# A change to a kernel

A Trainium2 kernel in raw Bass. Each change is traced through the code before it is run; then its result is given, and at the end why.

## The inputs

From the reference program:

~~~python
D_MODEL = 2048
BATCH = 1
SEQ = 256
DEPTH = 2
HEAD_DIM = 128
ATTN_HEADS = 12
ATTN_WIDTH = ATTN_HEADS * HEAD_DIM
DILATION_PATTERNS = ((128, 1), (512, 4), (2048, 16))
ATTN_BLOCK = 128
CONV_WIDTH = 1536
CONV_KERNEL = 3
RET_HEADS = 12
RET_HEAD_DIM = 128
RET_WIDTH = RET_HEADS * RET_HEAD_DIM
RET_CHUNK = 128
ROPE_BASE = 10000.0
NORM_EPS = 1e-6
IN_WIDTHS = (ATTN_WIDTH, ATTN_WIDTH, ATTN_WIDTH, ATTN_WIDTH,
             CONV_WIDTH, CONV_WIDTH, CONV_WIDTH, CONV_WIDTH,
             RET_WIDTH, RET_WIDTH, RET_WIDTH, RET_WIDTH,
             D_MODEL, D_MODEL, D_MODEL)
N_IN = sum(IN_WIDTHS)
kernel_name = "hybrid_dilated_conv_retention_gated_merge"
_drawn_inputs = setup_inputs
def setup_inputs(seed: int = 0) -> dict:
    key = jax.random.key(seed)
    ks = jax.random.split(key, 11)
    f32 = jnp.float32
    x = jax.random.normal(ks[0], (BATCH, SEQ, D_MODEL), f32)
    pre_norm_g = 1.0 + 0.1 * jax.random.normal(ks[1], (DEPTH, D_MODEL), f32)
    post_norm_g = 1.0 + 0.1 * jax.random.normal(ks[2], (DEPTH, D_MODEL), f32)
    w_in = jax.random.normal(ks[3], (DEPTH, D_MODEL, N_IN), f32) * (D_MODEL ** -0.5)
    conv_w = jax.random.normal(ks[4], (DEPTH, CONV_KERNEL, CONV_WIDTH), f32) * (CONV_KERNEL ** -0.5)
    conv_b = 0.02 * jax.random.normal(ks[5], (DEPTH, CONV_WIDTH), f32)
    w_branch_a = jax.random.normal(ks[6], (DEPTH, ATTN_WIDTH, D_MODEL), f32) * (ATTN_WIDTH ** -0.5)
    w_branch_c = jax.random.normal(ks[7], (DEPTH, CONV_WIDTH, D_MODEL), f32) * (CONV_WIDTH ** -0.5)
    w_branch_r = jax.random.normal(ks[8], (DEPTH, RET_WIDTH, D_MODEL), f32) * (RET_WIDTH ** -0.5)
    w_out = jax.random.normal(ks[9], (DEPTH, D_MODEL, D_MODEL), f32) * (D_MODEL ** -0.5)
    return {"x": x, "pre_norm_g": pre_norm_g, "post_norm_g": post_norm_g, "w_in": w_in,
            "conv_w": conv_w, "conv_b": conv_b, "w_branch_a": w_branch_a,
            "w_branch_c": w_branch_c, "w_branch_r": w_branch_r, "w_out": w_out}
def setup_inputs(seed=0):
    import zlib
    import numpy as np
    out = dict(_drawn_inputs(seed))
    spreads = {}
    factors = {'conv_b': 3.398}
    for name, (base, spread) in spreads.items():
        noise = np.random.default_rng([zlib.crc32(name.encode()), seed]).standard_normal(out[name].shape)
        drawn = base * np.exp(spread * noise) if base else spread * noise
        out[name] = __import__('jax').numpy.asarray(drawn.astype(out[name].dtype))
    for name, factor in factors.items():
        out[name] = (out[name] * factor).astype(out[name].dtype)
    return out
~~~

## The kernel

This version passes the check below. Parts that the changes do not touch are left out, as marked.

~~~python
import math
from contextlib import ExitStack
import numpy as np
import concourse.bass as bass
from concourse import mybir
F32 = mybir.dt.float32
F32R = mybir.dt.float32r
ALU = mybir.AluOpType
ACT = mybir.ActivationFunctionType
AX_X = mybir.AxisListType.X
P = 128
DEPTH = 2
D_MODEL = 2048
SEQ = 256
TILES = SEQ // P
WIDTH = 1536
HEADS = WIDTH // P
DILATIONS = ((128, 1), (512, 4), (2048, 16))
ROPE_BASE = 10000.0
EPS = 1e-6
COLS = 512
HPB = COLS // P
GROUPS = WIDTH // COLS
OUT_BLOCKS = D_MODEL // COLS
KT = D_MODEL // P
KT_MIX = WIDTH // P
CHUNK = 4
HALF = 2
RAW_SLOTS = 5
SPLIT_SLOTS = 4
SIDE_BANKS = 4
MIXERS = ("attention", "conv", "retention")
SECTION = {"attention": {"q": 0, "k": 1, "v": 2, "z": 3},
           "conv": {"u": 4, "b": 5, "c": 6, "z": 7},
           "retention": {"q": 8, "k": 9, "v": 10, "z": 11}}
ROLES = {"attention": "vqkz", "conv": "bzuc", "retention": "vqkz"}
GATES_AT = 12 * GROUPS
X_STEPS = TILES * KT // HPB
MERGE_TURNED = 2
PLAIN_TAIL = tuple(("gate", j) for j in range(OUT_BLOCKS)) + tuple(("branch", j) for j in range(OUT_BLOCKS))
TAIL = {"attention": PLAIN_TAIL, "conv": PLAIN_TAIL, "retention": PLAIN_TAIL}
PAIRED_GATES = {"attention": (2,), "conv": (2,), "retention": (2,)}
CONST_PARTS = (("ident", P), ("log_count", 3 * P), ("causal", 3 * P), ("cos", TILES * 64),
               ("sin", TILES * 64), ("neg_sin", TILES * 64), ("gamma_q", TILES * HEADS),
               ("gamma_v", TILES * HEADS))
CONST_AT, CONST_COLS = {}, 0
# ... lines 47 to 49 left out
PARAM_COLS = KT + 4 * KT_MIX
# ... lines 51 to 57 left out
        for kind, j in TAIL[mixer]:
# ... lines 59 to 65 left out
BLOCKS = layer_blocks()
NBLOCKS = len(BLOCKS)
PER_BLOCK_GROUP = len(ROLES["attention"])
MIXER_BLOCKS = PER_BLOCK_GROUP * GROUPS + 2 * OUT_BLOCKS
BLOCK_NO = {b[3]: n for n, b in enumerate(BLOCKS)}
def gate_block(mixer, j):
    return BLOCK_NO["gate", mixer, "", j]
def branch_block(mixer, j):
    return BLOCK_NO["branch", mixer, "", j]
def first_block(mixer, g):
    return MIXER_BLOCKS * MIXERS.index(mixer) + PER_BLOCK_GROUP * g
PAIRS = sorted([gate_block(m, j) for m in MIXERS for j in PAIRED_GATES[m]]
               + [first_block("conv", g) + 2 for g in range(GROUPS)])
GATE_PAIRS = [n for n in PAIRS if BLOCKS[n][3][0] == "gate"]
PAIR_OF = {n + i: n for n in PAIRS for i in range(2)}
PRODUCTS = {"p1": ((0, 0), None), "q5": ((0, 0), (1, 0)), "p6": ((0, 0), (1, 1)), "p7": ((1, 0), (1, 1)),
            "q3": ((1, 1), None), "p2": ((0, 1), None), "q4": ((0, 0), (0, 1))}
PAIR_ORDER = ("p1", 0, "q5", 0, "p6", 0, "p7", 0, "q3", 1, "p2", 1, "q4", 1, 1)
PAIR_CHUNK_ORDER = ((0, 0), (1, 0), (0, 2), (1, 1), (0, 3), (1, 2), (0, 1), (1, 3))
SUM_AFTER = {"q5": "p1", "p6": "q5", "p7": "p6", "q4": "p2"}
def layer_units():
    units, n = [], 0
    while n < NBLOCKS:
        if n in PAIRS:
            at = [2 * CHUNK, 2 * CHUNK]
            for step in PAIR_ORDER:
                if step in PRODUCTS:
                    units += [(step, n, part) for part in range(CHUNK // HALF)]
                else:
                    units.append(("half", n + step, at[step]))
                    at[step] += HALF
            n += 2
        else:
            units += [("half", n, k) for k in range(0, BLOCKS[n][2], HALF)]
            n += 1
    return units
UNITS = layer_units()
HALVES = len(UNITS)
def touches(n, unit):
    kind, m, _at = unit
    return m == n if kind == "half" else n in (m, m + 1)
FIRST_HALF = [min(h for h, u in enumerate(UNITS) if touches(n, u)) for n in range(NBLOCKS)] + [HALVES]
LAST_HALF = [max(h for h, u in enumerate(UNITS) if touches(n, u)) for n in range(NBLOCKS)]
UNIT_AT = {u: h for h, u in enumerate(UNITS)}
FIRST_NORMAL = [min(h for h, u in enumerate(UNITS) if u[:2] == ("half", n)) for n in range(NBLOCKS)]
PAIRED = 2
PAIR_CHUNKS = PAIRED * KT // CHUNK
CROSSED = PAIRED * CHUNK // HALF
FINE = 3
def place(l, h):
    if l > 0 or h >= PAIR_CHUNKS * CHUNK // HALF:
        return UNITS[h]
    i, part = (h % PAIRED, h // PAIRED) if h < CROSSED else divmod(h, CHUNK // HALF)
    return "half", i % PAIRED, CHUNK * (i // PAIRED) + HALF * part
def layer_chunks():
    chunks, n = [], 0
    while n < NBLOCKS:
        if n in PAIRS:
            chunks += [(n + i, c) for i, c in PAIR_CHUNK_ORDER]
            n += 2
        else:
            chunks += [(n, c) for c in range(BLOCKS[n][2] // CHUNK)]
            n += 1
    return chunks
CHUNK_LIST = layer_chunks()
CHUNKS = len(CHUNK_LIST)
PAIRED_LIST = [(i % PAIRED, i // PAIRED) for i in range(PAIR_CHUNKS)] + CHUNK_LIST[PAIR_CHUNKS:]
def chunk_list(l):
    return CHUNK_LIST if l else PAIRED_LIST
def chunk_and_part(l, h):
    kind, n, at = place(l, h)
    if kind == "half":
        return chunk_list(l).index((n, at // CHUNK)), at % CHUNK // HALF
    (i, c), _added = PRODUCTS[kind]
    return CHUNK_LIST.index((n + i, c)), at
def last_use():
    uses = {}
    for l in range(DEPTH):
        for h in range(HALVES):
            i, _part = chunk_and_part(l, h)
            uses[l, i] = h
            kind, n, at = place(l, h)
            if kind in PRODUCTS and PRODUCTS[kind][1] is not None and at == 0:
                i, c = PRODUCTS[kind][1]
                uses[l, CHUNK_LIST.index((n + i, c))] = h
    return uses
LAST_USE = last_use()
def raw_slots():
    free_at, held, out = [None] * RAW_SLOTS, [0] * RAW_SLOTS, {}
    for l in range(DEPTH):
        for i in range(CHUNKS):
            s = min(range(RAW_SLOTS), key=lambda s: (free_at[s] is not None, free_at[s] or (0, 0), s))
            out[l, i] = s, held[s], free_at[s]
            free_at[s] = l, LAST_USE[l, i]
            held[s] += 1
    return out
SLOT_OF = raw_slots()
AHEAD = SPLIT_SLOTS
def split_before(j):
    return [0] if j == 0 else [2 * j - 1, 2 * j]
X_HALVES = 2 * OUT_BLOCKS - 1
EARLY = SPLIT_SLOTS
LAST = NBLOCKS - 1
X_ORDER = ((0, 0), (0, 1), (1, 0), (1, 1), (0, 2), (1, 2), (0, 3), (1, 3))
XT_PARTS = ((0, 1), (1, 2)) + tuple((k, k + HALF) for k in range(HALF, KT, HALF))
XT_BEHIND = {2: 1, 3: 2}
PIECES = 3
WARM = 4
assert NBLOCKS % 2 == 0
B = KT // HALF
SQ = 32
QUADS = P // SQ
TURNS = ((0, 3), (3, 6), (6, 9), (9, 12), (12, 14), (14, 16))
STARTS = [0]
for _kind, _n, _at in UNITS:
    STARTS.append(STARTS[-1] + (1 if _kind in PRODUCTS else TILES))
def unit_after(n, at):
    return next(h for h in range(HALVES) if STARTS[h] >= STARTS[FIRST_HALF[n]] + TILES * at)
def due(table, offset=0):
    out = {}
    for mixer, whats in table.items():
        for g in range(GROUPS):
            for what, at in whats:
                out.setdefault(unit_after(first_block(mixer, g), at) + offset, []).append((what, mixer, g))
    return out
def pieces(what, at):
    return [(what + str(i), at + i) for i in range(len(TURNS))]
PE_DUE = due({
# ... lines 194 to 196 left out
ACT_DUE = due({
# ... lines 198 to 203 left out
DVE_DUE = due({
# ... lines 205 to 210 left out
EVICT_DUE = {LAST_HALF[n] + AHEAD: n for n in range(NBLOCKS - 1)}
VALUES_LATE = 4
for _n in [first_block("attention", g) for g in range(1, GROUPS)]:
    EVICT_DUE[LAST_HALF[_n] + AHEAD + VALUES_LATE] = EVICT_DUE.pop(LAST_HALF[_n] + AHEAD)
SQUARES_FROM = B + 3
X_AFTER = {5: (0, 1), 6: (2, 3)}
EVICT_DUE[SQUARES_FROM + OUT_BLOCKS + 2] = EVICT_DUE.pop(LAST_HALF[0] + AHEAD)
MERGE_AT = [LAST_HALF[branch_block("retention", j)] + 1 for j in range(OUT_BLOCKS)]
MERGE_DUE = {MERGE_AT[j] + 2: j for j in range(MERGE_TURNED, OUT_BLOCKS)}
MERGE_DRAIN_DUE = {h + AHEAD: j for h, j in MERGE_DUE.items()}
MERGE_TURN_DUE = {MERGE_AT[j] + i + AHEAD: (j, i) for j in range(MERGE_TURNED) for i in range(len(TURNS))}
MERGE_LEAD_DUE = {MERGE_AT[j] + len(TURNS) + AHEAD: j for j in range(MERGE_TURNED)}
MERGE_TRAIL_DUE = {h + 1: j for h, j in MERGE_LEAD_DUE.items()}
RESIDUAL_DUE = FIRST_HALF[BLOCK_NO["out", "", "", 0]] + AHEAD + 1
def side_list():
    steps = [("x", t, j) for t, j in X_ORDER]
    for h, (kind, n, at) in enumerate(UNITS):
        if kind in ("p1", "q5") and at == 0:
            steps.append(("pair", kind, n))
        for what, mixer, g in PE_DUE.get(h, []):
            steps += [(what, mixer, g, i) for i in range(HPB if what == "scores" else HPB // 2)]
        if h in MERGE_DUE:
            steps += [("merge", MERGE_DUE[h], t) for t in range(TILES)]
    return steps
SIDE_LIST = side_list()
SIDE_STEPS = len(SIDE_LIST)
STEP = {key: m for m, key in enumerate(SIDE_LIST)}
READY_STEPS = [sum(key[0] != "pair" for key in SIDE_LIST[:m]) for m in range(SIDE_STEPS + 1)]
FORMS = {"p6": 0, "q3": 1, "p7": 2, "q5": 3}
FORM_STEPS = ("whole", "sums", "lead", "trail")
FORMS_FROM = 2 * B
PAIR_COPY_DUE = {UNIT_AT[kind, n, 1] + AHEAD: (kind, n) for n in PAIRS for kind in ("p1", "p6", "p7")}
PAIR_REST_DUE = {UNIT_AT[kind, n, 1] + AHEAD + 1: (kind, n) for n in PAIRS for kind in ("p6", "p7")}
SUM_DUE = {UNIT_AT[before, n, 1]: (kind, n) for n in PAIRS for kind, before in SUM_AFTER.items()}
def build(nc, x, xT, w_in, w_attention, w_conv, w_retention, w_out, post_g, params, consts, out):
    weights = {
        "w_in": w_in.rearrange("l (k p) n -> p (l k) n", p=P),
        "attention": w_attention.rearrange("l (k p) n -> p (l k) n", p=P),
        "conv": w_conv.rearrange("l (k p) n -> p (l k) n", p=P),
        "retention": w_retention.rearrange("l (k p) n -> p (l k) n", p=P),
        "w_out": w_out.rearrange("l (k p) n -> p (l k) n", p=P),
    }
    bounce = {what: nc.dram_tensor(f"bounce_{what}", (P, TILES * COLS), F32).ap() for what in ("q", "k", "z")}
    x_rows = x.rearrange("(t p) d -> p t d", p=P)
    out_rows = out.rearrange("(t p) d -> p t d", p=P)
    with ExitStack() as ctx:
        def sb(name, shape, dt=F32):
            return ctx.enter_context(nc.sbuf_tensor(name, shape, dt))
        def sem(name):
            return ctx.enter_context(nc.semaphore(name))
        raw = sb("raw", [P, RAW_SLOTS, CHUNK * COLS])
# ... lines 262 to 269 left out
        vq_sb = sb("vq_sb", [P, 2, TILES, COLS])
        v_sb, q_sb = vq_sb[:, 0], vq_sb[:, 1]
        post_gain = vq_sb[:, :, :, :].rearrange("p a t c -> p (a t c)")
# ... lines 273 to 285 left out
        ps = [ctx.enter_context(nc.psum_tensor(f"ps{i}", [P, COLS], F32)) for i in range(8)]
        def const(name):
            a, b = CONST_AT[name]
            return cst[:, a:b]
# ... lines 290 to 295 left out
        def pre_gain(l, k):
            return par_all[:, l * PARAM_COLS + k:l * PARAM_COLS + k + 1]
        def tap(l, i, ch):
            at = l * PARAM_COLS + KT + i * KT_MIX + ch
            return par_all[:, at:at + 1]
        def conv_bias(l, ch):
            return tap(l, 3, ch)
        x_ssq, x_sum, x_rstd, x_sq = stat[:, 56:64], stat[:, 0:2], stat[:, 2:4], stat[:, 4:6]
# ... lines 304 to 306 left out
        o_ssq, o_rstd = stat[:, 40:48], stat[:, 48:56]
# ... lines 308 to 329 left out
        post_gain_in = sem("post_gain_in")
# ... lines 331 to 357 left out
        o_ssq_ready = sem("o_ssq_ready")
        o_mean = sem("o_mean")
        o_pow = sem("o_pow")
        o_rstd_ready = sem("o_rstd_ready")
        ret_gated = sem("ret_gated")
        out_lead = sem("out_lead")
        merged_ready = sem("merged_ready")
        merged_turned = sem("merged_turned")
        merged_trail = sem("merged_trail")
        y_squared = sem("y_squared")
        y_sum_ready = sem("y_sum_ready")
        y_rstd_ready = sem("y_rstd_ready")
        residual_out = sem("residual_out")
        output_out = sem("output_out")
        summed = sem("summed")
        form_summed = sem("form_summed")
        form_lead = sem("form_lead")
        form_trail = sem("form_trail")
        pair_copied = sem("pair_copied")
        pair_rest = sem("pair_rest")
        gate_ready = sem("gate_ready")
        sp_passed = sem("sp_passed")
        pool_passed = sem("pool_passed")
        def chunk_landed(l, i):
            slot, before, _free = SLOT_OF[l, i]
            return raw_in[slot], 16 * (before + 1)
        def split_done(l, h):
            return trail_ready, l * HALVES + h + 1
        def done_half(l, h):
            return half_done, l * HALVES + (SPLIT_SLOTS + h + 1)
        def done_block(l, n):
            if l == 0 and n < PAIRED:
                return done_half(l, max(h for h in range(FIRST_HALF[PAIRED]) if place(l, h)[1] == n))
            return done_half(l, LAST_HALF[n])
        def done_product(l, kind, n):
            return done_half(l, UNIT_AT[kind, n, CHUNK // HALF - 1])
        def moved_out(l, n):
            return evicted[n % 2], l * (TILES * NBLOCKS // 2) + TILES * (n // 2 + 2)
        def bank_free(l, n):
            return evicted[n % 2], l * (TILES * NBLOCKS // 2) + TILES * (n // 2 + 1)
        def step_no(l, m):
            return l * SIDE_STEPS + m - X_STEPS
        def bank_no(l, m):
            return step_no(l, m) % SIDE_BANKS
        def step_ready(l, m):
            return side_ready, l * READY_STEPS[SIDE_STEPS] + READY_STEPS[m] - X_STEPS + 1
        def step_drained(l, m):
            return drained[bank_no(l, m)], step_no(l, m) // SIDE_BANKS + 2
        def side_bank_free(l, m):
            return drained[bank_no(l, m)], step_no(l, m) // SIDE_BANKS + 1
        def x_no(t, j):
            return X_ORDER.index((t, j))
        def x_added(l, t, j):
            return x_new[j], (l - 1) * TILES + t + 1
        def y_in_place(l, t, j):
            n = LAST - OUT_BLOCKS + 1 + j
            return evicted[n % 2], l * (TILES * NBLOCKS // 2) + TILES * (n // 2 + 1) + t + 1
        def count(semaphore, per_layer):
            return lambda l, n: (semaphore, l * per_layer + n)
# ... lines 417 to 421 left out
        def turned(l, what, mixer, g):
            if what == "probs":
                return probs_turned, len(TURNS) * (l * GROUPS + g + 1)
            if what == "prod":
                return prod_turned, l * GROUPS + g + 1
            if what == "z":
                return z_turned, l * 3 * GROUPS + group_no[mixer, g] + 1
            i = GROUPS * (mixer == "retention") + g
            return {"q": q_turned, "k": k_turned}[what], l * 2 * GROUPS + i + 1
        def trips(l, what, mixer, g):
            if what == "k":
                return l * 2 * GROUPS + GROUPS * (mixer == "retention") + g + 1
            return l * 3 * GROUPS + group_no[mixer, g] + 1
        def pair_no(l, n):
            return l * len(PAIRS) + PAIRS.index(n)
        def gate_sigmoids(l, n):
            return gate_ready, TILES * (2 * (l * len(GATE_PAIRS) + GATE_PAIRS.index(PAIR_OF[n])) + n - PAIR_OF[n] + 1)
        def pair_tile(n, i, t):
            kind, _mixer, _role, j = BLOCKS[n][3]
            if kind == "gate":
                return gates[:, t, COLS * (j + i):COLS * (j + i + 1)]
            return quads((v_sb, q_sb)[i], t)
        def in_order(n, ap):
            return ap if BLOCKS[n][3][0] == "gate" else cut(ap)
        def merge_step(j, t):
            return STEP["merge", j, t]
        def lead_no(mixer, g, t):
            return TILES * group_no[mixer, g] + t + 1
        def merge_lead_no(j, t):
            return TILES * 3 * GROUPS + TILES * j + t + 1
        def bank(n, t):
            return ps[2 * (n % 2) + t]
        def side(l, m):
            return ps[4 + bank_no(l, m)]
        def tok(t):
            return slice(t * P, (t + 1) * P)
        def head(h):
            return slice(h * P, (h + 1) * P)
        def out_source(mixer, t):
            return heads4(work2[:, t, :]) if mixer == "conv" else zT(mixer)[:, :, tok(t)]
        def zT(mixer):
            return qT if mixer == "conv" else kT
        def by_quad(tile):
            return tile.rearrange("p t c -> p (t c)").rearrange("p (j t h a) -> p j t h a", j=QUADS, t=TILES, h=HPB)
        def quads(tile, t):
            return by_quad(tile)[:, :, t]
        def head_quads(tile, t, h):
            return by_quad(tile)[:, :, t, h]
        def cut(ap):
            return ap.rearrange("p (h j a) -> p j h a", h=HPB, j=QUADS)
        def cut_head(ap):
            return ap.rearrange("p (j a) -> p j a", j=QUADS)
        def heads4(ap):
            return ap.rearrange("p (h c) -> p h c", h=HPB)
        block = ctx.enter_context(nc.Block())
        @block.sync
        def _(sp):
            def xT_load(part):
                a, b = XT_PARTS[part]
                if part in XT_BEHIND:
                    sp.wait_ge(xT_in[XT_BEHIND[part]], 16)
                sp.dma_start(xT_sb[:, a:b, :], xT[:, a:b, :]).then_inc(xT_in[part], 16)
            def raw_load(l, name, tiles, col, c, a, b, i, done):
                sp.dma_start(
                    raw[:, SLOT_OF[l, i][0], a * COLS:b * COLS].rearrange("p (k n) -> p k n", k=b - a),
                    weights[name][:, l * tiles + c * CHUNK + a:l * tiles + c * CHUNK + b, col:col + COLS],
                ).then_inc(done, 16)
            for l in range(DEPTH):
                for i, (n, c) in enumerate(chunk_list(l)):
# ... lines 491 to 514 left out
                    if free_at is not None:
                        sp.wait_ge(*split_done(*free_at))
                    elif i >= PIECES + 1:
                        sp.wait_ge(*split_done(0, PIECES - 1))
                    sp.sem_inc(sp_passed, 1)
                    raw_load(l, name, tiles, col, c, 0, CHUNK, i, raw_in[slot])
# ... lines 521 to 528 left out
                        sp.wait_ge(*x_added(DEPTH, t, j))
                        sp.dma_start(out_rows[:, t, cols], gates[:, t, cols]).then_inc(output_out, 16)
            sp.wait_ge(output_out, 16 * TILES * OUT_BLOCKS)
        @block.gpsimd
        def _(pool):
            def wait(semaphore, value):
                pool.wait_ge(semaphore, value)
                pool.sem_inc(pool_passed, 1)
            def rstd(src, mean_sem, mean_value, dst, width, n):
                pool.tensor_scalar(dst, src, 1.0 / width, EPS, ALU.mult, ALU.add).then_inc(mean_sem, 1)
                pool.wait_ge(mean_sem, mean_value)
                return pool.tensor_tensor(dst, dst, exponent[:, 0:n], ALU.pow)
            pool.memset(exponent[:, :], -0.5).then_inc(zeroed, 1)
            for t in range(TILES):
                pool.memset(y_ssq[t][:, OUT_BLOCKS:], EPS).then_inc(zeroed, 1)
            pool.wait_ge(zeroed, 1 + TILES)
            pool.wait_ge(half_done, SPLIT_SLOTS + 6)
            pool.dma_start(cst[:, :], consts).then_inc(tables_in, 16)
            for l in range(DEPTH):
                for j in range(OUT_BLOCKS if l else 0):
                    cols = slice(COLS * j, COLS * (j + 1))
                    wait(*x_added(l, TILES - 1, j))
                    pool.dma_start(out_rows[:, :, cols], gates[:, :, cols]).then_inc(residual_out, 16)
                wait(x_sum_ready, l + 1)
                rstd(x_sum, x_mean, l + 1, x_rstd, D_MODEL, 2).then_inc(x_pow, 1)
                pool.wait_ge(x_pow, l + 1)
                pool.tensor_tensor(x_sq, x_rstd, x_rstd, ALU.mult).then_inc(x_rstd_ready, 1)
                for g in range(GROUPS):
                    wait(o_ssq_ready, l * GROUPS + (g + 1))
                    rstd(o_ssq, o_mean, l * GROUPS + (g + 1), o_rstd, P, 8).then_inc(o_pow, 1)
                    pool.wait_ge(o_pow, l * GROUPS + (g + 1))
                    by_tile = o_rstd.rearrange("p (h t) -> p h t", t=TILES)
                    pool.tensor_tensor(by_tile, by_tile, x_rstd.unsqueeze(1).to_broadcast((P, HPB, TILES)),
                                       ALU.mult).then_inc(o_rstd_ready, 1)
                pool.dma_start(post_gain, post_g[l:l + 1, :].to_broadcast((P, D_MODEL))).then_inc(post_gain_in, 16)
                for t in range(TILES):
                    wait(y_sum_ready, TILES * l + t + 1)
                    pool.tensor_tensor(y_rstd[:, t:t + 1], y_sum[:, t:t + 1], exponent[:, 0:1],
                                       ALU.pow).then_inc(y_rstd_ready, 1)
            pool.wait_ge(residual_out, 16 * OUT_BLOCKS * (DEPTH - 1))
        @block.tensor
        def _(pe):
            def transposes(l, m, sources):
                pe.wait_ge(*side_bank_free(l, m))
                for i, s in enumerate(sources):
                    last = pe.transpose(side(l, m)[:, head(i)], s, ident)
                last.then_inc(side_ready, 1)
            def side_steps(l, what, mixer, g):
# ... lines 577 to 591 left out
                elif what == "values":
# ... lines 593 to 599 left out
                    for i in range(HPB // 2):
# ... lines 601 to 609 left out
                        last.then_inc(side_ready, 1)
            def wait_stationary(l, n, k, tiles):
                kind, mixer, _role, j = BLOCKS[n][3]
                if n == 0 and l == 0:
# ... lines 614 to 617 left out
                elif kind == "branch" and j == 0 and k == 0:
                    done = TILES * GROUPS * (MIXERS.index(mixer) + 1)
                    pe.wait_ge(out_trail, l * (TILES * GROUPS * len(MIXERS)) + done)
                elif kind == "out" and j == 0 and k % HPB == 0 and k // HPB < MERGE_TURNED:
                    pe.wait_ge(merged_trail, TILES * (MERGE_TURNED * l + k // HPB + 1))
                elif kind == "out" and j == 0 and k % HPB == 0:
                    for t in range(TILES):
                        pe.wait_ge(*step_drained(l, merge_step(k // HPB, t)))
            def product(l, h, what, n, part):
                slot = (l * HALVES + h) % SPLIT_SLOTS
                p_step, q_step, again = STEP["pair", "p1", n], STEP["pair", "q5", n], False
                if part == 0:
# ... lines 630 to 634 left out
                    elif what in ("p6", "p7"):
                        pe.wait_ge(pair_copied, 2 * pair_no(l, n) + 1 + (what == "p7"))
                    elif what == "q3":
                        pe.wait_ge(*bank_free(l, n + 1))
                pe.wait_ge(*split_done(l, h))
                if what in ("p1", "p6", "p7"):
                    acc, again = side(l, p_step), what != "p1"
# ... lines 642 to 659 left out
                last.then_inc(half_done, 1)
            def multiply(l, h, tiles=(0, 1), amid=None):
                what, n, k0 = place(l, h)
                if what in PRODUCTS:
# ... lines 664 to 669 left out
                begun = n in PAIR_OF and n != PAIR_OF[n]
                wait_stationary(l, n, k0, tiles)
                if first and not begun and tiles[0] == 0:
                    pe.wait_ge(*bank_free(l, n))
                if l == 0 and h < FINE:
                    pe.wait_ge(first_trail, h + 1)
                else:
                    pe.wait_ge(*split_done(l, h))
                for i in range(HALF):
                    if l == 0 and (n == 0 or h < FINE) and i > 0:
                        if n == 0:
                            wait_stationary(l, n, k0 + i, tiles)
                        pe.wait_ge(*split_done(l, h))
                    k = k0 + i
                    wl = w_lead[:, slot, i * COLS:(i + 1) * COLS]
# ... lines 685 to 698 left out
            def x_step(l, t, j):
                pe.wait_ge(*x_added(l, t, j))
                transposes(l, x_no(t, j), [gates[:, t, head(HPB * j + i)] for i in range(HPB)])
# ... lines 702 to 734 left out
                x_step(l + 1, 1, 1)
                for h, (t, j) in enumerate(X_ORDER[EARLY:]):
                    multiply(l + 1, h, (1,))
                    x_step(l + 1, t, j)
        @block.scalar
        def _(act):
            def split_lead(l, h):
                what, n, _at = place(l, h)
                i, part = chunk_and_part(l, h)
                part = part * HALF * COLS
                if l == 0 and part == 0 and 0 < i < PIECES:
                    act.wait_ge(lead_half_in[i], 16)
                elif what in SUM_AFTER and part == 0:
                    act.wait_ge(summed, len(SUM_AFTER) * pair_no(l, n) + list(SUM_AFTER).index(what) + 1)
                elif part == 0 or (l == 0 and i < PIECES):
                    act.wait_ge(*chunk_landed(l, i))
                act.wait_ge(half_done, l * HALVES + (h + 1))
                if l == 0 and h < FINE:
                    for k in range(HALF):
                        cols = slice(k * COLS, (k + 1) * COLS)
                        act.activation(w_lead[:, h, cols], raw[:, i, part + k * COLS:part + (k + 1) * COLS],
                                       ACT.Copy).then_inc(lead_ready if k == HALF - 1 else first_lead, 1)
                    return
                act.activation(w_lead[:, (l * HALVES + h) % SPLIT_SLOTS, :], raw[:, SLOT_OF[l, i][0], part:part + HALF * COLS],
                               ACT.Copy).then_inc(lead_ready, 1)
            def evict(l, n):
# ... lines 761 to 763 left out
                if kind == "mix":
                    copy_to = {("attention", "v"): v_sb, ("attention", "q"): q_sb, ("attention", "k"): k_sb,
                               ("conv", "b"): k_sb}.get((mixer, role))
                    if copy_to is not None:
                        act.wait_ge(*done_block(l, n))
                        before = {("attention", "v"): j - 1}.get((mixer, role), -1)
                        if before >= 0:
                            act.wait_ge(*step_ready(l, STEP["values", "attention", before, HPB // 2 - 1]))
                        for t in range(TILES):
                            if role in "qkub":
# ... lines 774 to 776 left out
                            else:
                                act.activation(copy_to[:, t, :], bank(n, t)[:, :], ACT.Copy,
                                               scale=x_rstd[:, t:t + 1]).then_inc(evicted[n % 2], 1)
                    elif role == "z":
                        act.wait_ge(*done_block(l, n))
                        for t in range(TILES):
                            act.activation(quads(z_sb, t), cut(bank(n, t)[:, :]), ACT.Sigmoid,
                                           scale=x_rstd[:, t:t + 1]).then_inc(sig_ready, 1)
                elif kind == "gate" and n in PAIR_OF:
                    act.wait_ge(*moved_out(l, n))
                    for t in range(TILES):
                        cols = slice(COLS * j, COLS * (j + 1))
                        act.activation(gates[:, t, cols], gates[:, t, cols], ACT.Sigmoid,
                                       scale=x_rstd[:, t:t + 1]).then_inc(gate_ready, 1)
                elif kind == "gate":
                    act.wait_ge(*done_block(l, n))
# ... lines 793 to 795 left out
                    for t in range(TILES):
                        act.activation(gates[:, t, COLS * j:COLS * (j + 1)], bank(n, t)[:, :],
                                       ACT.Sigmoid, scale=x_rstd[:, t:t + 1]).then_inc(evicted[n % 2], 1)
                elif kind == "out":
                    act.wait_ge(*done_block(l, n))
                    for t in range(TILES):
                        square_y(l, n, t)
            def pair_copy(l, what, n):
# ... lines 804 to 810 left out
                elif what == "p1" and MIXERS.index(mixer) == 1:
                    for before in range(j, j + 2):
                        act.wait_ge(*moved_out(l, branch_block(MIXERS[0], before)))
                elif what == "p1" and mixer == MIXERS[0] and j == 0 and l > 0:
                    act.wait_ge(residual_out, l * (16 * OUT_BLOCKS))
# ... lines 816 to 823 left out
            def form_lead_of(l):
                act.wait_ge(form_summed, 5 * (l + 1))
                for t in range(TILES):
                    act.activation(sh_lead[:, 2 * t:2 * t + 2], forms[:, 2 * t:2 * t + 2], ACT.Copy).then_inc(form_lead, 1)
            def square_y(l, n, t):
                j = BLOCKS[n][3][3]
                act.activation(z_sb[:, t, :], bank(n, t)[:, :], ACT.Square, scale=D_MODEL ** -0.5,
                               accum_out=y_ssq[t][:, j:j + 1]).then_inc(y_squared, 1)
            def lead_of_step(l, s, dst):
                act.wait_ge(*step_ready(l, s))
                act.activation(dst, heads4(side(l, s)[:, :]), ACT.Copy).then_inc(out_lead, 1)
            def send_away(l, what, mixer, g):
# ... lines 836 to 844 left out
                elif mixer == "retention":
                    act.wait_ge(*rotated_tiles(l, TILES * (2 * g + "qk".index(what) + 1)))
                elif what == "prod":
                    act.wait_ge(conv_joined, l * (TILES * GROUPS) + TILES * (g + 1))
# ... lines 849 to 852 left out
            def bring_back(l, what, mixer, g):
                tile = {"q": q_sb, "prod": q_sb, "k": k_sb, "z": z_sb}[what].rearrange("p t c -> p (t c)")
                to = "q" if what == "prod" else what
                act.wait_ge(away[to], 16 * trips(l, to, mixer, g))
                rows = bounce[to].rearrange("(i b) (j c) -> j b i c", i=QUADS, j=QUADS)
                for j in range(QUADS):
                    act.dma_start(tile[SQ * j:SQ * (j + 1), :].rearrange("b (i c) -> b i c", i=QUADS),
                                  rows[j]).then_inc(back[to], 16)
# ... lines 861 to 887 left out
            def x_lead_of(l, t, j):
                m = x_no(t, j)
                act.wait_ge(*step_ready(l, m))
                for i in range(HPB):
                    k = HPB * j + i
                    last = act.activation(hT_lead[:, k, tok(t)], side(l, m)[:, head(i)], ACT.Copy,
                                          scale=pre_gain(l, k))
                last.then_inc(x_lead, 1)
            def xT_lead_of(k):
                for part, (a, _b) in enumerate(XT_PARTS):
                    if k == a:
                        act.wait_ge(xT_in[part], 16)
                act.activation(hT_lead[:, k, :], xT_sb[:, k, :], ACT.Copy,
                               scale=pre_gain(0, k)).then_inc(xT_lead, 1)
# ... lines 902 to 905 left out
            for l in range(DEPTH):
# ... lines 907 to 932 left out
                for h in range(X_HALVES if l else 1, HALVES + AHEAD):
# ... lines 934 to 967 left out
                    if h in MERGE_LEAD_DUE:
                        j = MERGE_LEAD_DUE[h]
                        act.wait_ge(merged_turned, len(TURNS) * (MERGE_TURNED * l + j + 1))
                        for t in range(TILES):
                            act.activation(hT_lead[:, HPB * j:HPB * (j + 1), tok(t)], (kT, qT)[j % 2][:, :, tok(t)],
# ... lines 973 to 986 left out
        def _(dve):
            def split_trail(l, h):
# ... lines 989 to 991 left out
                if l == 0 and h < FINE:
# ... lines 993 to 1001 left out
                    return
                dve.wait_ge(lead_ready, l * HALVES + (h + 1))
                dve.tensor_tensor(w_trail[:, s, :], raw[:, SLOT_OF[l, i][0], part:part + HALF * COLS],
                                  w_lead[:, s, :].bitcast(F32), ALU.subtract).then_inc(trail_ready, 1)
            def chunk_sum(l, what, n):
                into, added = [CHUNK_LIST.index((n + i, c)) for i, c in PRODUCTS[what]]
                dst = raw[:, SLOT_OF[l, into][0], :]
                dve.wait_ge(*split_done(l, UNIT_AT[SUM_AFTER[what], n, CHUNK // HALF - 1]))
                dve.wait_ge(*chunk_landed(l, into))
                dve.wait_ge(*chunk_landed(l, added))
                dve.tensor_tensor(dst, dst, raw[:, SLOT_OF[l, added][0], :], ALU.add).then_inc(summed, 1)
            def pair_rest_of(l, what, n):
                p_step, q_step = STEP["pair", "p1", n], STEP["pair", "q5", n]
                i, t = {"p6": (1, 0), "p7": (0, 1)}[what]
                if what == "p6":
                    dve.wait_ge(*done_product(l, "q5", n))
                    dve.wait_ge(pair_copied, 2 * pair_no(l, n) + 2)
                else:
                    dve.wait_ge(*step_drained(l, p_step))
# ... lines 1021 to 1026 left out
            def form_work(l, what):
                f11, f12, f21, f22 = [forms[:, f] for f in range(len(FORMS))]
                if what == "whole":
                    for t in range(TILES):
                        k = slice(0, 2 * CHUNK)
                        dve.tensor_tensor(forms[:, 2 * t:2 * t + 2].rearrange("p f k s -> p (f k) s"),
                                          hT_lead[:, k, tok(t)].bitcast(F32), hT_trail[:, k, tok(t)].bitcast(F32),
                                          ALU.add).then_inc(form_summed, 1)
                elif what == "sums":
                    dve.wait_ge(form_summed, 5 * l + 2)
# ... lines 1037 to 1040 left out
                    dve.wait_ge(form_summed, 5 * l + 4)
                    dve.tensor_tensor(f12, f12, f11, ALU.add).then_inc(form_summed, 1)
                elif what == "trail":
                    for t in range(TILES):
# ... lines 1045 to 1047 left out
            def rotate(l, n, g, role):
                dst = q_sb if role == "q" else k_sb
                dve.wait_ge(*done_block(l, n))
                for t in range(TILES):
                    src = bank(n, t)[:, :].rearrange("p (h s f) -> p h s f", h=HPB, s=2)
                    sin_part = work2[:, 1, :].rearrange("p (h s f) -> p h s f", h=HPB, s=2)
                    if t > 0:
                        dve.wait_ge(*rotated_tiles(l, TILES * (2 * g + "qk".index(role)) + t))
                    for s in range(2):
                        table = rope["neg_sin" if s == 0 else "sin"][:, t, :]
# ... lines 1058 to 1127 left out
            def gain_y(l, n, t):
                j = BLOCKS[n][3][3]
                cols = slice(COLS * j, COLS * (j + 1))
                dve.tensor_tensor(merged[:, t, cols], bank(n, t)[:, :], post_gain[:, cols],
                                  ALU.mult).then_inc(evicted[n % 2], 1)
            def mean_y(l, t):
                dve.wait_ge(y_squared, l * (TILES * OUT_BLOCKS) + TILES * (OUT_BLOCKS - 1) + t + 1)
                dve.tensor_reduce(y_sum[:, t:t + 1], y_ssq[t], AX_X, ALU.add).then_inc(y_sum_ready, 1)
            def trail_of_step(l, s, lead_count, lead, dst):
                dve.wait_ge(*lead_steps(l, lead_count))
                dve.tensor_tensor(dst, heads4(side(l, s)[:, :]), lead.bitcast(F32),
                                  ALU.subtract).then_inc(drained[bank_no(l, s)], 1)
# ... lines 1140 to 1240 left out
            def square_of(ap, row, col, inner):
                rows = ap[SQ * row:SQ * (row + 1)].rearrange("p a (b x) -> p a b x", b=inner)
                return rows[:, :, :, SQ * col:SQ * (col + 1)]
# ... lines 1244 to 1274 left out
            def x_trail_of(l, t, j):
                m = x_no(t, j)
                dve.wait_ge(x_lead, (l - 1) * X_STEPS + (m + 1))
                for i in range(HPB):
                    k = HPB * j + i
                    last = dve.scalar_tensor_tensor(hT_trail[:, k, tok(t)], side(l, m)[:, head(i)],
                                                    pre_gain(l, k), hT_lead[:, k, tok(t)].bitcast(F32),
                                                    ALU.mult, ALU.subtract)
                last.then_inc(drained[bank_no(l, m)], 1)
# ... lines 1284 to 1291 left out
            def xT_trail_of(k):
                dve.wait_ge(xT_lead, k + 1)
                dve.scalar_tensor_tensor(hT_trail[:, k, :], xT_sb[:, k, :], pre_gain(0, k),
                                         hT_lead[:, k, :].bitcast(F32), ALU.mult, ALU.subtract).then_inc(xT_trail, 1)
            def add_y(l, t, j):
                cols = slice(COLS * j, COLS * (j + 1))
                dve.wait_ge(y_rstd_ready, TILES * l + t + 1)
                dve.wait_ge(residual_in[j], 16 * (l + 2))
                dve.wait_ge(*y_in_place(l, t, j))
                dve.scalar_tensor_tensor(gates[:, t, cols], merged[:, t, cols], y_rstd[:, t:t + 1],
                                         gates[:, t, cols], ALU.mult, ALU.add).then_inc(x_new[j], 1)
# ... lines 1303 to 1405 left out
    by_tile = lambda a: a.reshape(TILES, P, -1).transpose(1, 0, 2).reshape(P, -1)
# ... lines 1407 to 1413 left out
def kernel(x, pre_norm_g, post_norm_g, w_in, conv_w, conv_b, w_branch_a, w_branch_c, w_branch_r, w_out):
    import concourse.bacc as bacc
    from concourse.bass_utils import run_bass_kernel_spmd
    def by_channel(a):
        a = np.asarray(a)
        return a.reshape(DEPTH, -1, P).transpose(2, 0, 1)
# ... lines 1420 to 1430 left out
    aps = [nc.dram_tensor(k, v.shape, mybir.dt.from_np(v.dtype), kind="ExternalInput").ap()
           for k, v in arrays.items()]
    out = nc.dram_tensor("out", (SEQ, D_MODEL), F32, kind="ExternalOutput").ap()
# ... lines 1434 to 1437 left out
~~~

## The check

Each version is built for the chip and then run in the instruction-level simulator with its race detector on. The run must end, and the outputs must be finite and agree with the reference within bounds. A version can fail by a data race, a semaphore race, a deadlock, NaN or inf, wrong values, a read of memory that it has not written, or a refusal by the build. The simulator fills memory that was never written with NaN and refuses most reads of bytes that still belong to an earlier tile.

## Change 1, to the kernel above

~~~diff
--- before.py
+++ after.py
@@ -78,11 +78,12 @@
                + [first_block("conv", g) + 2 for g in range(GROUPS)])
 GATE_PAIRS = [n for n in PAIRS if BLOCKS[n][3][0] == "gate"]
 PAIR_OF = {n + i: n for n in PAIRS for i in range(2)}
-PRODUCTS = {"p1": ((0, 0), None), "q5": ((0, 0), (1, 0)), "p6": ((0, 0), (1, 1)), "p7": ((1, 0), (1, 1)),
+PRODUCTS = {"p1": ((0, 0), None), "q5": ((0, 0), (1, 0)), "p6": ((0, 0), (1, 1)), "p7": ((1, 1), (1, 0)),
             "q3": ((1, 1), None), "p2": ((0, 1), None), "q4": ((0, 0), (0, 1))}
-PAIR_ORDER = ("p1", 0, "q5", 0, "p6", 0, "p7", 0, "q3", 1, "p2", 1, "q4", 1, 1)
-PAIR_CHUNK_ORDER = ((0, 0), (1, 0), (0, 2), (1, 1), (0, 3), (1, 2), (0, 1), (1, 3))
-SUM_AFTER = {"q5": "p1", "p6": "q5", "p7": "p6", "q4": "p2"}
+SUMMED_BY_DVE, SUMMED_BY_DMA = ("p6", "q4"), ("q5", "p7")
+PAIR_ORDER = ("p1", "q3", 0, 0, 0, 0, "q5", "p2", "p6", 1, 1, "q4", "p7", 1, 1)
+PAIR_CHUNK_ORDER = ((0, 0), (1, 1), (0, 2), (0, 3), (0, 1), (1, 2), (1, 3))
+SUM_AFTER = {"q5": "p1", "p6": "q5", "q4": "p6", "p7": "q5"}
 def layer_units():
     units, n = [], 0
     while n < NBLOCKS:
@@ -145,7 +146,7 @@
             i, _part = chunk_and_part(l, h)
             uses[l, i] = h
             kind, n, at = place(l, h)
-            if kind in PRODUCTS and PRODUCTS[kind][1] is not None and at == 0:
+            if kind in SUMMED_BY_DVE and at == 0:
                 i, c = PRODUCTS[kind][1]
                 uses[l, CHUNK_LIST.index((n + i, c))] = h
     return uses
@@ -241,7 +242,9 @@
 FORMS_FROM = 2 * B
 PAIR_COPY_DUE = {UNIT_AT[kind, n, 1] + AHEAD: (kind, n) for n in PAIRS for kind in ("p1", "p6", "p7")}
 PAIR_REST_DUE = {UNIT_AT[kind, n, 1] + AHEAD + 1: (kind, n) for n in PAIRS for kind in ("p6", "p7")}
-SUM_DUE = {UNIT_AT[before, n, 1]: (kind, n) for n in PAIRS for kind, before in SUM_AFTER.items()}
+SUM_DUE = {UNIT_AT[SUM_AFTER[kind], n, 1]: (kind, n) for n in PAIRS for kind in SUMMED_BY_DVE}
+TRANSFER_DUE = {UNIT_AT[SUM_AFTER[kind], n, 1]: (kind, n) for n in PAIRS for kind in SUMMED_BY_DMA}
+NORM_DUE = {h: g for h, dues in DVE_DUE.items() for what, _mixer, g in dues if what == "norm"}
 def build(nc, x, xT, w_in, w_attention, w_conv, w_retention, w_out, post_g, params, consts, out):
     weights = {
         "w_in": w_in.rearrange("l (k p) n -> p (l k) n", p=P),
@@ -370,6 +373,7 @@
         residual_out = sem("residual_out")
         output_out = sem("output_out")
         summed = sem("summed")
+        sum_in = sem("sum_in")
         form_summed = sem("form_summed")
         form_lead = sem("form_lead")
         form_trail = sem("form_trail")
@@ -432,6 +436,10 @@
             if what == "k":
                 return l * 2 * GROUPS + GROUPS * (mixer == "retention") + g + 1
             return l * 3 * GROUPS + group_no[mixer, g] + 1
+        def sum_made(l, kind, n):
+            return summed, len(SUMMED_BY_DVE) * pair_no(l, n) + SUMMED_BY_DVE.index(kind) + 1
+        def sum_landed(l, kind, n):
+            return sum_in, 16 * (len(SUMMED_BY_DMA) * pair_no(l, n) + SUMMED_BY_DMA.index(kind) + 1)
         def pair_no(l, n):
             return l * len(PAIRS) + PAIRS.index(n)
         def gate_sigmoids(l, n):
@@ -538,6 +546,18 @@
                 pool.tensor_scalar(dst, src, 1.0 / width, EPS, ALU.mult, ALU.add).then_inc(mean_sem, 1)
                 pool.wait_ge(mean_sem, mean_value)
                 return pool.tensor_tensor(dst, dst, exponent[:, 0:n], ALU.pow)
+            def transfer_sum(l, what, n):
+                (i, c), (added, row) = PRODUCTS[what]
+                name, col, tiles, _what = BLOCKS[n + added]
+                slot = SLOT_OF[l, CHUNK_LIST.index((n + i, c))][0]
+                if what == "q5":
+                    wait(*split_done(l, UNIT_AT["p1", n, CHUNK // HALF - 1]))
+                else:
+                    wait(*split_done(l, UNIT_AT["q3", n, CHUNK // HALF - 1]))
+                    wait(*sum_made(l, "p6", n))
+                at = l * tiles + row * CHUNK
+                pool.dma_start(raw[:, slot, :].rearrange("p (k n) -> p k n", k=CHUNK),
+                               weights[name][:, at:at + CHUNK, col:col + COLS], accum_op=ALU.add).then_inc(sum_in, 16)
             pool.memset(exponent[:, :], -0.5).then_inc(zeroed, 1)
             for t in range(TILES):
                 pool.memset(y_ssq[t][:, OUT_BLOCKS:], EPS).then_inc(zeroed, 1)
@@ -553,14 +573,19 @@
                 rstd(x_sum, x_mean, l + 1, x_rstd, D_MODEL, 2).then_inc(x_pow, 1)
                 pool.wait_ge(x_pow, l + 1)
                 pool.tensor_tensor(x_sq, x_rstd, x_rstd, ALU.mult).then_inc(x_rstd_ready, 1)
-                for g in range(GROUPS):
-                    wait(o_ssq_ready, l * GROUPS + (g + 1))
-                    rstd(o_ssq, o_mean, l * GROUPS + (g + 1), o_rstd, P, 8).then_inc(o_pow, 1)
-                    pool.wait_ge(o_pow, l * GROUPS + (g + 1))
-                    by_tile = o_rstd.rearrange("p (h t) -> p h t", t=TILES)
-                    pool.tensor_tensor(by_tile, by_tile, x_rstd.unsqueeze(1).to_broadcast((P, HPB, TILES)),
-                                       ALU.mult).then_inc(o_rstd_ready, 1)
-                pool.dma_start(post_gain, post_g[l:l + 1, :].to_broadcast((P, D_MODEL))).then_inc(post_gain_in, 16)
+                for h in range(HALVES):
+                    if h in TRANSFER_DUE:
+                        transfer_sum(l, *TRANSFER_DUE[h])
+                    if h in NORM_DUE:
+                        g = NORM_DUE[h]
+                        wait(o_ssq_ready, l * GROUPS + (g + 1))
+                        rstd(o_ssq, o_mean, l * GROUPS + (g + 1), o_rstd, P, 8).then_inc(o_pow, 1)
+                        pool.wait_ge(o_pow, l * GROUPS + (g + 1))
+                        by_tile = o_rstd.rearrange("p (h t) -> p h t", t=TILES)
+                        pool.tensor_tensor(by_tile, by_tile, x_rstd.unsqueeze(1).to_broadcast((P, HPB, TILES)),
+                                           ALU.mult).then_inc(o_rstd_ready, 1)
+                        if g == GROUPS - 1:
+                            pool.dma_start(post_gain, post_g[l:l + 1, :].to_broadcast((P, D_MODEL))).then_inc(post_gain_in, 16)
                 for t in range(TILES):
                     wait(y_sum_ready, TILES * l + t + 1)
                     pool.tensor_tensor(y_rstd[:, t:t + 1], y_sum[:, t:t + 1], exponent[:, 0:1],
@@ -744,8 +769,10 @@
                 part = part * HALF * COLS
                 if l == 0 and part == 0 and 0 < i < PIECES:
                     act.wait_ge(lead_half_in[i], 16)
-                elif what in SUM_AFTER and part == 0:
-                    act.wait_ge(summed, len(SUM_AFTER) * pair_no(l, n) + list(SUM_AFTER).index(what) + 1)
+                elif what in SUMMED_BY_DVE and part == 0:
+                    act.wait_ge(*sum_made(l, what, n))
+                elif what in SUMMED_BY_DMA and part == 0:
+                    act.wait_ge(*sum_landed(l, what, n))
                 elif part == 0 or (l == 0 and i < PIECES):
                     act.wait_ge(*chunk_landed(l, i))
                 act.wait_ge(half_done, l * HALVES + (h + 1))
~~~

### Trace

1. The hunks in order.
 - `PRODUCTS["p7"]` becomes `((1, 1), (1, 0))`. New tuples `SUMMED_BY_DVE` and `SUMMED_BY_DMA`; new `PAIR_ORDER`, `PAIR_CHUNK_ORDER` (seven chunks, no (1, 0)) and `SUM_AFTER`.
 - `last_use`: only the products summed on the vector engine extend the added chunk's life.
 - `SUM_DUE` is narrowed; `TRANSFER_DUE` and `NORM_DUE` are added.
 - New semaphore `sum_in`, with helpers `sum_made` and `sum_landed`.
 - `transfer_sum` on the pool queue: an accumulating DMA into a `raw` slot.
 - The pool's `g` loop becomes an `h` loop with transfers and norms interleaved.
 - `split_lead` waits on `summed` or `sum_in`.

2. The unit order of one pair, offsets from its first unit. Old: p1 0-1, half 2, q5 3-4, half 5, p6 6-7, half 8, p7 9-10, half 11, q3 12-13, half 14, p2 15-16, half 17, q4 18-19, halves 20, 21. New: p1 0-1, q3 2-3, halves of n 4-7, q5 8-9, p2 10-11, p6 12-13, halves 14-15, q4 16-17, p7 18-19, halves 20-21. Both make 22 units. The halves of n run k = 8, 10, 12, 14, which is chunks 2 and 3; so do those of n + 1. K coverage closes.

3. Are the operands algebraically the same? Slot (0,0) holds B00 for p1. q5's transfer adds (1,0), p6 adds (1,1) and q4 adds (0,1). The old order built the same sums in that slot. p7 was (1,0) plus (1,1), now (1,1) plus (1,0). q3 reads (1,1) at 2-3, before p7 changes it. Values close.

4. Which lookup could miss the removed chunk? `chunk_and_part` uses only the first member of each product: (0,0), (1,1), (0,1), all in the list. `last_use` looks up the second member for p6 (1,1) and q4 (0,1) only. `transfer_sum` addresses (1,0) in DRAM through `BLOCKS[n + added]` with `row * CHUNK` = 0. The lookups close.

5. Can a `raw` slot be reloaded too soon? (0,1) is read by q4's sum; `uses` marks q4 part 0 (offset 16), whose trail follows the `sum_made` wait of `split_lead`. (1,1) ends at p7 part 1 (19), (0,0) at q4 part 1 (17). Each reload waits `split_done(*free_at)`. Long-lived chunks are (0,0), (1,1) and (0,1), leaving two slots to stream (0,2), (0,3), (1,2), (1,3). The loads go in list order and their frees precede the consumers needing them. Slots close.

6. Is the accumulating DMA legal and ordered? `pool.dma_start(..., accum_op=ALU.add)` is on the pool queue, and the Trainium skill, on DMA bandwidth and descriptors, allows accumulate only there and warns that nothing holds the bytes between its read and its write. q5's transfer waits split_done of p1 part 1, after the load landed and both p1 reads finished. p7's waits q3's splits and `sum_made(l, "p6", n)`, the last other reader of (1,1). `split_lead` waits for the full multiple of 16 before reading. The p6 sum waits q5's trail, hence the landed transfer. Memory ordering closes for `raw`; dtype is F32 on both sides.

7. Can `sum_in` be met by the wrong transfer? q5 waits 16·(2·pair + 1), p7 16·(2·pair + 2). p7's DMA issues only after p6's sum, which follows q5's landing. The next pair's q5 follows that pair's p1 split, behind p7's on the same ordered split stream. One transfer is in flight at a time. `summed` counts p6 as 1 and q4 as 2, and `SUM_DUE` puts p6 at offset 9 and q4 at 13, in that order. Semaphore counting closes.

8. Does the pool's loop block itself? p7's transfer is keyed at offset 9, as is the p6 sum on the vector queue. Norms keep g order, and the gain DMA still follows g = 2. A norm sharing offset 9 would make the pool wait for a p6 sum that could sit behind that norm on the vector queue. DVE_DUE's table is left out, so no collision is shown.

9. Side banks. The p1 bank `side(l, p_step)` is held from p1 to p7's copy: formerly offsets 0 to 10, now 0 to 19. `side_bank_free` makes step m + 4 wait for step m's drain. Four or more other side steps issued between p1 and p7 would stop the tensor queue before p7 itself. p1 and q5 are two of the `SIDE_LIST` steps; others come from `PE_DUE`, partly left out. Exposure grows, without a shown count.

10. Drain timing of p7. `PAIR_COPY_DUE` is `UNIT_AT[kind, n, 1] + AHEAD`: p7 moves from 10 + 4 = 14 to 19 + 4 = 23. `PAIR_REST_DUE` moves from 15 to 24. Meanwhile `EVICT_DUE` is `LAST_HALF[n] + AHEAD`. `touches` counts every product for both blocks, so `LAST_HALF[n]` is 19 in both orders (q4 before, p7 now), and the eviction of n is due at 23.

11. What does that reverse? Before, copy 14, rest 15, evict 23. Now the copy and the eviction of n share 23, and the rest comes at 24, after the eviction. The rest of p7 names `{"p6": (1, 0), "p7": (0, 1)}`, so tile (0, 1), which is block n, row tile 1; that is a tile that the eviction of n must finish. `pair_rest_of` waits `step_drained(l, p_step)` on the vector queue.

12. Which waits tie them? The printed ACT `evict` waits `moved_out(l, n)` for a paired gate before its sigmoid, so some eviction moves bank n into the gates tile first. The semaphore `pair_rest` exists, and the Trainium skill's Vector engine page says program order does not make a same-engine read-after-write safe. A vector eviction that waits for this pair's p7 rest would then wait at 23 for an increment issued by its own queue at 24. The ACT sigmoid at 23 could likewise stand before the p7 copy. Without such a wait, the eviction would act on tile (0, 1) before its p7 contribution is settled. The vector body and loop order (`side_work`, `pair_rest_of`, parts of `evict`) are left out, so the exact form is not printed.

13. Other tensor waits: p6 waits `pair_copied` at 2·pair + 1 from p1's copy (due 5), well before 12; p7 waits +2 from p6's copy (due 17), before 18 is reached on the tensor queue. q3 waits `bank_free(l, n + 1)` ten units earlier than before. The previous odd block's eviction is due at its `LAST_HALF` + AHEAD, offset about 3. ACT and the vector engine run four units ahead of the tensor engine, so that is met without a cycle.

14. Weighing. The transfers, slots and counters hold. The unaltered drain schedule does not fit the new order: p7's rest falls one turn after the eviction that finishes the same tile, and the side bank is held about twice as long. Either most naturally ends as a queue waiting for work behind it; a data race or wrong sum is the alternative where no wait links them. The forecast is a deadlock, with moderate confidence because the joining lines are not printed.

Verdict before the run: it deadlocks (chance of passing: 40 in 100).

### Result

The version failed with a data race.

~~~text
RaceCondition: Single-core race (core 0)
READ(vq_sb) without proper synchronization with prior op WRITE(vq_sb) which is DVE instruction #380, but this READ is only synchronized with DVE instructions through #375.
Prior Instruction I-19336 : DVE TensorTensor out=[dt.float32@vq_sb_set+128:[[2048, 128], [256, 4], [1, 128]]] in=[dt.float32@ps1_set:[[512, 128], [32, 4], [128, 4], [1, 32]], dt.float32@vq_sb_set+128:[[2048, 128], [256, 4], [1, 128]]] op=AluOpType.add  update:S[evicted0]++1
Current Instruction I-19340 : DVE TensorTensor wait:S[drained0]>=7 out=[dt.float32@vq_sb_set+1152:[[2048, 128], [256, 4], [1, 128]]] in=[dt.float32@ps5_set:[[512, 128], [32, 4], [128, 4], [1, 32]], dt.float32@vq_sb_set+128:[[2048, 128], [256, 4], [1, 128]]] op=AluOpType.subtract  update:S[drained1]++1
~~~

## Trying a fix

Step 11 found it: `vq_sb+128` is tile (0, 1); I-19336, the turn-23 eviction from `ps1`, adds into it, then I-19340, p7's turn-24 rest, reads it. The new `PAIR_ORDER`, with `PAIR_REST_DUE` left as it is, is at fault: p7's rest must precede both evictions.

~~~diff
--- before.py
+++ after.py
@@ -82,5 +82,5 @@
             "q3": ((1, 1), None), "p2": ((0, 1), None), "q4": ((0, 0), (0, 1))}
 SUMMED_BY_DVE, SUMMED_BY_DMA = ("p6", "q4"), ("q5", "p7")
-PAIR_ORDER = ("p1", "q3", 0, 0, 0, 0, "q5", "p2", "p6", 1, 1, "q4", "p7", 1, 1)
+PAIR_ORDER = ("p1", "q3", 0, 0, 0, 0, "q5", "p6", "p2", "p7", 1, 1, "q4", 1, 1)
 PAIR_CHUNK_ORDER = ((0, 0), (1, 1), (0, 2), (0, 3), (0, 1), (1, 2), (1, 3))
 SUM_AFTER = {"q5": "p1", "p6": "q5", "q4": "p6", "p7": "q5"}
~~~

p7 takes units 14 and 15, so its copy falls at 19 and its rest at 20, before the evictions at 23 and 25. q4 ends at 19, keeping block n's eviction due. p6 at 10 still follows its sum at 9, and p7's wait for p6's copy at 15 closes no printed cycle. The five slots still suffice. Left-out queue bodies and a norm meeting p7's transfer remain the risks; passing is likelier than not. Chance of passing: 70 in 100.

The patched version passed the check.

The run confirms that moving p7 ahead of block n's eviction cures the fault (it was not run on a chip). The DMA sums stay. Given up is room for p7's transfer: issued from trip 9, it is now read at unit 14 instead of 18, and p2 no longer separates q5 from p6. The pass does not test the p6 and p2 swap alone, nor show it to be needed.

## Why change 1 failed

The deciding rule is on the Trainium skill's Vector engine page: queue order does not make a same-engine read-after-write safe. Before the change the p7 rest was due at 15 and the eviction of n at 23, so the rest read the tile first and needed no wait on that write.

A chip would be harmed too (not run): even a completed write hands the rest a tile with bank n's sum already added, where the original order read it before.

The trace in hindsight. Step 11 reached the cause: "Before, copy 14, rest 15, evict 23", then rest at 24. Step 12 went wrong. It supposed "A vector eviction that waits for this pair's p7 rest", a wait that no printed line contains, and step 14 ranked the resulting deadlock above the race.

The printed facts pointed elsewhere. ACT's `copy_to` has no ("conv", "u") entry, so that block's eviction likely fell to the vector engine. The rest's printed p7 wait is only `step_drained(l, p_step)`, which names the drain of the p1 side bank and no eviction's semaphore. That leaves the read-after-write on one queue that step 12 itself cited.

Step 12's other alternative, that the eviction acts before the p7 contribution is settled, is not what the message shows; the rest reads tile (0, 1) and writes (1, 1).

The side-bank suspicion of step 9 was not what stopped the run. The patched version does not settle it for the failing order, because it drains that bank earlier, with p7's copy due at 19 instead of 23.

To carry over. When a reordering of units moves a step whose due trip is computed from its unit, recompute every due trip of the steps sharing its tile. If a read moves behind an in-place update on the same vector queue, check which value it should see and whether a wait covers the write.
